# A change to a kernel

A Trainium2 kernel in Tile. Each change is traced through the code before it is run; then its result is given, and at the end why.

## The inputs

From the reference program:

~~~python
D_MODEL = 1024
BATCH = 1
SEQ = 512
DEPTH = 2
RW_HEADS = 8
RW_HEAD_DIM = 64
RW_WIDTH = RW_HEADS * RW_HEAD_DIM
RW_DECAY_RANK = 64
RW_ICLR_RANK = 64
RW_GATE_RANK = 128
RW_COLS = 3 * RW_WIDTH + RW_DECAY_RANK + RW_ICLR_RANK + RW_GATE_RANK
RW_GN_EPS = 64e-5
RET_HEADS = 4
RET_QK_DIM = 64
RET_V_DIM = 128
RET_QK_WIDTH = RET_HEADS * RET_QK_DIM
RET_V_WIDTH = RET_HEADS * RET_V_DIM
RET_COLS = 2 * RET_QK_WIDTH + 2 * RET_V_WIDTH
RET_CHUNK = 128
ROPE_BASE = 10000.0
SG_GROUPS = 4
SG_CHUNK = 128
SG_WIDTH = 512
SG_GROUP_DIM = SG_WIDTH // SG_GROUPS
SG_COLS = 2 * SG_WIDTH
N_BRANCH = 3
BRANCH_WIDTH = 512
GATE_COLS = N_BRANCH * D_MODEL
IN_COLS = RW_COLS + RET_COLS + SG_COLS + GATE_COLS
D_FF = 2816
CONV_WIDTH = 3
EPS = 1e-6
kernel_name = "hybrid_rwkv7_retention_sgu_gated_merge"
~~~

The reference program's inputs, by name, type and shape:

~~~text
x: float32 [1, 512, 1024]
norm1_g: float32 [2, 1024]
w_in: float32 [2, 1024, 7424]
rw_mu: float32 [2, 1792]
rw_w0: float32 [2, 512]
rw_w_up: float32 [2, 64, 512]
rw_a0: float32 [2, 512]
rw_a_up: float32 [2, 64, 512]
rw_g_up: float32 [2, 128, 512]
rw_k_k: float32 [2, 512]
rw_k_a: float32 [2, 512]
rw_r_k: float32 [2, 8, 64]
rw_lnx_g: float32 [2, 8, 64]
rw_lnx_b: float32 [2, 8, 64]
sg_ln_g: float32 [2, 512]
sg_ln_b: float32 [2, 512]
sg_w_s: float32 [2, 4, 128, 128]
sg_b: float32 [2, 4, 128]
w_branch: float32 [2, 3, 512, 1024]
w_out: float32 [2, 1024, 1024]
norm2_g: float32 [2, 1024]
ffn_w_up: float32 [2, 1024, 5632]
ffn_conv_w: float32 [2, 3, 5632]
ffn_conv_b: float32 [2, 5632]
ffn_w_down: float32 [2, 2816, 1024]
final_g: float32 [1024]
~~~

## The kernel

This version passes the check below. Parts that the changes do not touch are left out, as marked.

~~~python
import math
from contextlib import ExitStack
import numpy as np
import concourse.bass as bass
from concourse import mybir
F32 = mybir.dt.float32
F32R = mybir.dt.float32r
AF = mybir.ActivationFunctionType
ALU = mybir.AluOpType
AX = mybir.AxisListType
ADD, SUB, MUL, POW, MAX = ALU.add, ALU.subtract, ALU.mult, ALU.pow, ALU.max
L = 2
D = 1024
S = 512
NC = 4
# ... lines 16 to 21 stand in the diff
for _n, _w in (("n1", 8), ("mu", 14), ("kk", 4), ("ka", 4), ("a0", 4), ("rk", 4), ("lg", 4), ("lb", 4),
               ("n2", 8), ("cw0", 44), ("cw1", 44), ("cw2", 44), ("cb", 44), ("fg", 8)):
    PC[_n] = _o
    _o += _w
NPC = _o
CC = {}
_o = 0
for _n, _w in (("ident", 128), ("mstr", 128), ("mmix", 384), ("tri", 128), ("trx", 128), ("bones", 128),
               ("ones", 128), ("bones2", 2), ("rmask", 512), ("kdec", 4), ("rdec", 2), ("mhalf", 32)):
    CC[_n] = _o
    _o += _w
NCC = _o
class Emit:
    def __init__(self, ctx, tc, a):
# ... lines 36 to 46 stand in the diff
    def nm(self, s):
        self.cnt += 1
        return f"{s}_{self.cnt}"
    def u(self, shape=(128, 512), dt=F32, n="u"):
        return self.up.tile(list(shape), dt, name=self.nm(n), tag="u")
    def acc(self, shape=(128, 512)):
# ... lines 53 to 73 stand in the diff
    def mm3(self, ps, w, x, start, stop):
        (wh, wl), (xh, xl) = w, x
        mm = self.nc.tensor.matmul
# ... lines 77 to 101 stand in the diff
                    o = pss[c // 2][:, c % 2, :]
                    ts = slice(c * 128, c * 128 + 128)
                    first = k == 0 and c % 2 == 0
                    nc.tensor.matmul(o, xl[:, ts], wh[:, ws], start=first, stop=False, skip_group_check=True)
# ... lines 106 to 126 stand in the diff
        nc.gpsimd.tensor_tensor(rs, ms, self.c("mhalf")[:, 0:4], op=POW)
        dg = self.u((128, 4, 128), n="dg")
        for c in range(NC):
# ... lines 130 to 144 stand in the diff
        return self.con[:, CC[n]:end]
    def p(self, n, j):
        return self.pc[:, PC[n] + j:PC[n] + j + 1]
# ... lines 148 to 188 stand in the diff
        cols = {}
        omu = self.small((128, 14), "omu")
        V.tensor_scalar(omu, self.pc[:, PC["mu"]:PC["mu"] + 14], -1.0, 1.0, op0=MUL, op1=ADD)
        ha0 = self.small((128, 4), "ha0")
        V.tensor_scalar(ha0, self.pc[:, PC["a0"]:PC["a0"] + 4], 0.5, None, op0=MUL)
        hka = self.small((128, 4), "hka")
# ... lines 195 to 238 stand in the diff
            f = self.small((128, 4), "f", bufs=10)
            V.reciprocal(f[:, 0:3], Eex[:, 128:512:128])
            V.tensor_tensor(f[:, 0:3], f[:, 0:3], Ein[:, 127:511:128], op=MUL)
# ... lines 242 to 283 stand in the diff
                for hh in range(2):
                    ks = slice(64 * hh, 64 * hh + 64)
                    T.matmul(pms[hh][:, c, :], bt[ks, cs], at[ks, cs], start=True, stop=True)
# ... lines 287 to 293 stand in the diff
        St = [None] * 4
        yT = []
        for c in range(NC):
# ... lines 297 to 306 stand in the diff
                    ks = slice(64 * hh, 64 * hh + 64)
                    pm = self.sm((128, 3, 128))
# ... lines 309 to 330 stand in the diff
                    T.matmul(py[:, ms], Rt[m][:, cs], St[m], start=True, stop=False, skip_group_check=True)
                for hh in range(2):
                    vs = slice(64 * hh, 64 * hh + 64)
                    o = py[:, m * 128 + 64 * hh:m * 128 + 64 * hh + 64]
# ... lines 335 to 357 stand in the diff
            V.tensor_scalar(s2, s2, 1.0 / 64, 64e-5, op0=MUL, op1=ADD)
            rs = self.small((128, 8), "rs8")
# ... lines 360 to 383 stand in the diff
        for b in range(4):
            P = slice(32 * b, 32 * b + 32)
            V.transpose(NS[P, :, :], MT[P, :, 32 * b:32 * b + 32].rearrange("p u t -> p t u"))
        for k in range(31):
            r, c = 31 - k, k + 1
            tmp = TMP[:, :r * c].rearrange("p (r c) -> p r c", c=c)
            V.tensor_tensor(tmp, NS[:, k + 1:, k:k + 1].to_broadcast([128, r, c]),
                            TS[:, k:k + 1, :c].to_broadcast([128, r, c]), op=MUL)
            V.tensor_tensor(TS[:, k + 1:, :c], TS[:, k + 1:, :c], tmp, op=ADD)
# ... lines 393 to 399 stand in the diff
            gs = slice(8 * g, 8 * g + 8)
            z = self.sm((128, 8, 32))
# ... lines 402 to 408 stand in the diff
            for i, u in enumerate(us):
                for q in (0, 64):
                    T.matmul(pt[q:q + 32, i, :], zs[q + 32:q + 64, i, :], MT[q + 32:q + 64, u, q + 32:q + 64], start=True, stop=True)
            for q in (0, 64):
                A.copy(MT[q:q + 32, gs, q + 32:q + 64], pt[q:q + 32])
# ... lines 414 to 425 stand in the diff
                T.matmul(pt[:, i, :], Z[64:128, i, :], MT[64:128, u, 64:128], start=True, stop=True)
# ... lines 427 to 443 stand in the diff
                ov = o.rearrange("p c (h e d) -> p (c h) e d", e=2, d=32)
                b = self.u((128, 8, 2, 32), n="rb_")
                V.tensor_tensor(ov, src, Cc.unsqueeze(2).to_broadcast([128, 8, 2, 32]), op=MUL)
                V.tensor_tensor(b[:, :, 0, :], src[:, :, 1, :], Ss, op=MUL)
                V.tensor_tensor(b[:, :, 1, :], src[:, :, 0, :], Ss, op=MUL)
                V.tensor_tensor(ov[:, :, 0, :], ov[:, :, 0, :], b[:, :, 0, :], op=SUB)
                V.tensor_tensor(ov[:, :, 1, :], ov[:, :, 1, :], b[:, :, 1, :], op=ADD)
                ro.append(o)
                if blk == 1:
                    kk = self.u((128, 2, 256), n="kd")
                    V.tensor_tensor(kk.rearrange("p c (h d) -> p c h d", d=64), o.rearrange("p c (h d) -> p c h d", d=64),
                                    self.c("kdec").unsqueeze(1).unsqueeze(3).to_broadcast([128, 2, 4, 64]), op=MUL)
# ... lines 456 to 468 stand in the diff
            pss = self.blkT(l, 18 + 2 * b)
# ... lines 470 to 500 stand in the diff
                Rn = self.small((128, 2, 128), "R")
                if c == 0:
                    V.tensor_copy(Rn, pk)
                else:
# ... lines 505 to 549 stand in the diff
            mv = self.small((128, 2), "bmv")
            V.bn_aggr(mv, st)
            ve = self.small((128, 1), "bve")
            V.tensor_scalar(ve, mv[:, 1:2], 1e-6, None, op0=ADD)
            rs = self.small((128, 1), "brs")
            nc.gpsimd.tensor_tensor(rs, ve, self.c("mhalf")[:, 0:1], op=POW)
# ... lines 556 to 567 stand in the diff
            V.tensor_tensor(t, pm, bs[:, g, :].unsqueeze(1).to_broadcast([128, 4, 128]), op=ADD)
# ... lines 569 to 637 stand in the diff
            A.activation(th, g, AF.Tanh, scale=0.5)
            V.scalar_tensor_tensor(th, th, 1.0, g, op0=ADD, op1=MUL)
            V.tensor_tensor(th, th, v, op=MUL)
            hi, lo = at(), at()
            A.copy(hi, th)
# ... lines 643 to 660 stand in the diff
                xd.append(d)
        return out, xd
_INV_FREQ = [float.fromhex(s) for s in (
    "0x1.0000000000000p+0 0x1.7c65c60000000p-1 0x1.1a9f260000000p-1 0x1.a3f4960000000p-2 "
    "0x1.3803020000000p-2 0x1.cfa0800000000p-3 0x1.5875480000000p-3 0x1.ffd7080000000p-4 "
    "0x1.7c47540000000p-4 0x1.1a88860000000p-4 0x1.a3d2fc0000000p-5 0x1.37ea0a0000000p-5 "
# ... lines 667 to 670 left out
    "0x1.ff5c2c0000000p-13 0x1.7bec160000000p-13 0x1.1a44b60000000p-13 0x1.a36e2e0000000p-14").split()]
def _constants():
    i = np.arange(128)
    con = {}
    con["ident"] = np.eye(128)
# ... lines 676 to 678 left out
    con["mmix"] = np.concatenate([lt, le, le], 1)
    mid = (i[:, None] <= 63) * np.ones((128, 128))
    con["tri"] = le - mid
    con["trx"] = lt - mid
    con["bones"] = ((i[:, None] // 64) == (i[None, :] // 64)).astype(np.float64)
    con["ones"] = np.ones((128, 128))
    con["bones2"] = ((i[:, None] // 64) == np.arange(2)[None]).astype(np.float64)
    lg = np.log(1.0 - 2.0 ** (-5.0 - np.arange(4))).astype(np.float32).astype(np.float64)
    rm = le[:, None, :] * np.exp(-(i[:, None, None] + 1.0) * lg[None, :, None]) * 0.125
    con["rmask"] = rm[:, [0, 2, 1, 3]].reshape(128, 512)
    con["kdec"] = np.exp((127.0 - i[:, None]) * lg[None]) * 0.125
    con["rdec"] = np.exp(128.0 * lg)[2 * np.arange(2)[None] + i[:, None] // 64]
    con["mhalf"] = np.full((128, 32), -0.5)
    c = np.concatenate([con[n] for n in CC], 1).astype(np.float32)
    ang = np.arange(S, dtype=np.float32)[:, None] * np.asarray(_INV_FREQ, np.float32)[None]
    cs = np.stack([np.cos(ang.astype(np.float64)), np.sin(ang.astype(np.float64))], 0)
    qd = np.exp((np.arange(S) % 128 + 1.0)[:, None] * lg[None])
    q = cs[:, :, None, :] * qd[None, :, :, None]
    k = np.repeat(cs[:, :, None, :], 4, 2)
    rot = np.concatenate([q, k], 0).reshape(4, 4, 128, 128).transpose(2, 0, 1, 3)
    return c, np.ascontiguousarray(rot).astype(np.float32)
def _chunks(w):
    K, N = w.shape
    return w.reshape(K // 128, 128, N // 128, 128).transpose(2, 1, 0, 3).reshape(N // 128, 128, K)
# ... lines 703 to 706 left out
def _layout(i):
    wall, wdn, pcols = [], [], []
    for l in range(L):
# ... lines 710 to 713 left out
        for j in range(2):
            parts.append(_tblock(w[:, RWC + 256 * j:RWC + 256 * j + 256]))
        for j in range(2):
            wv = w[:, RWC + 512 + 512 * j:RWC + 1024 + 512 * j].reshape(D, 4, 128)
            for e in range(2):
                parts.append(_tblock(wv[:, [e, e + 2]].reshape(D, 256)))
# ... lines 720 to 733 left out
        pcols.append(np.concatenate([_cols(c[n]) for n in PC], 1))
# ... lines 735 to 758 left out
~~~

## The check

Each version is built for the chip and then run in the instruction-level simulator with its race detector on. The run must end, and the outputs must be finite and agree with the reference within bounds. A version can fail by a data race, a semaphore race, a deadlock, NaN or inf, wrong values, a read of memory that it has not written, or a refusal by the build. The simulator fills memory that was never written with NaN and refuses most reads of bytes that still belong to an earlier tile. Tile gives a tile its slot at its first write; tiles of one tag take their slots in the order in which the code first writes them, while other ready work may be reordered; a deadlock over slots is found when the kernel is built.

## Change 1, to the kernel above

~~~diff
--- before.py
+++ after.py
@@ -16,6 +16,7 @@
 NFF = 22
 DFF = 2816
 RWC, RETC, SGC = 1792, 1536, 1024
+NU, NR, NFP = 36, 29, 18
 EXP_HALF = math.exp(-0.5)
 PC = {}
 _o = 0
@@ -36,11 +37,13 @@
         self.tc, self.nc, self.a = tc, tc.nc, a
         tp = lambda n, b, **k: ctx.enter_context(tc.tile_pool(name=n, bufs=b, **k))
         self.cp = tp("cp", 1)
-        self.wp = tp("wp", 3)
-        self.up = tp("up", 61)
+        self.wp = tp("wp", 4)
+        self.up = tp("up", NU)
+        self.rg = tp("rg", NR)
         self.sp = tp("sp", 2)
         self.pa = tp("pa", 3, space=bass.MemoryType.PSUM)
-        self.ps = tp("ps", 4, space=bass.MemoryType.PSUM)
+        self.ps = tp("ps", 3, space=bass.MemoryType.PSUM)
+        self.pf = tp("pf", 1, space=bass.MemoryType.PSUM)
         self.py = tp("py", 1, space=bass.MemoryType.PSUM)
         self.dp = tp("dp", 1, space=bass.MemoryType.DRAM)
         self.cnt = 0
@@ -53,21 +56,28 @@
         return self.pa.tile(list(shape), F32, name=self.nm("acc"), tag="acc")
     def sm(self, shape=(128, 512)):
         return self.ps.tile(list(shape), F32, name=self.nm("sm"), tag="sm")
+    def fs(self, shape=(128, 512)):
+        return self.pf.tile(list(shape), F32, name=self.nm("fs"), tag="fs")
     def small(self, shape, n="s", bufs=None):
         kw = {} if bufs is None else {"bufs": bufs}
         return self.sp.tile(list(shape), F32, name=self.nm(n), tag=n, **kw)
-    def wunit(self, src, n=1024):
+    def rw(self, shape, n, bufs):
+        return self.rwp.tile(list(shape), F32, name=self.nm(n), tag=n, bufs=bufs)
+    def r(self, shape=(128, 512), dt=F32, n="r"):
+        return self.rg.tile(list(shape), dt, name=self.nm(n), tag="r")
+    def wunit(self, src, n=512):
         nc = self.nc
-        raw = self.wp.tile([128, 1024], F32, name=self.nm("wr"), tag="wr")
-        hi = self.wp.tile([128, 1024], F32R, name=self.nm("wh"), tag="wh")
-        lo = self.wp.tile([128, 1024], F32R, name=self.nm("wl"), tag="wl")
+        raw = self.wp.tile([128, 512], F32, name=self.nm("wr"), tag="wr")
+        hi = self.wp.tile([128, 512], F32R, name=self.nm("wh"), tag="wh")
+        lo = self.wp.tile([128, 512], F32R, name=self.nm("wl"), tag="wl")
         with self.tc.high_priority():
             nc.sync.dma_start(raw[:, :n], src)
             nc.scalar.copy(hi[:, :n], raw[:, :n])
             nc.vector.tensor_tensor(lo[:, :n], raw[:, :n], hi[:, :n], op=SUB)
         return hi, lo
-    def split(self, src):
-        hi, lo = self.u(dt=F32R, n="hi"), self.u(dt=F32R, n="lo")
+    def split(self, src, al=None):
+        al = al or self.u
+        hi, lo = al(dt=F32R, n="hi"), al(dt=F32R, n="lo")
         self.nc.scalar.copy(hi, src)
         self.nc.vector.tensor_tensor(lo, src, hi, op=SUB)
         return hi, lo
@@ -77,25 +87,26 @@
         mm(ps, wh, xl, start=start, stop=False)
         mm(ps, wh, xh, start=False, stop=False)
         mm(ps, wl, xh, start=False, stop=stop)
-    def matF(self, ps, units, xs):
-        k = 0
-        for hi, lo, off, nk in units:
+    def matF(self, ps, src, xs):
+        K = len(xs)
+        for k0 in range(0, K, 4):
+            nk = min(4, K - k0)
+            hi, lo = self.wunit(src[:, k0 * 128:(k0 + nk) * 128], nk * 128)
             for j in range(nk):
-                sl = slice(off + j * 128, off + j * 128 + 128)
-                self.mm3(ps, (hi[:, sl], lo[:, sl]), xs[k], k == 0, k == len(xs) - 1)
-                k += 1
+                k = k0 + j
+                sl = slice(j * 128, j * 128 + 128)
+                self.mm3(ps, (hi[:, sl], lo[:, sl]), xs[k], k == 0, k == K - 1)
     def colF(self, l, idx):
-        hi, lo = self.wunit(self.a["wall"][l, idx])
         ps = self.acc()
-        self.matF(ps, [(hi, lo, 0, 8)], self.h)
+        self.matF(ps, self.a["wall"][l, idx], self.h)
         return ps
     def blkT(self, l, idx):
         nc = self.nc
         pss = [self.acc((128, 2, 256)), self.acc((128, 2, 256))]
-        for q in range(2):
-            wh, wl = self.wunit(self.a["wall"][l, idx + q])
-            for j in range(4):
-                k = 4 * q + j
+        for q in range(4):
+            wh, wl = self.wunit(self.a["wall"][l, idx + q // 2][:, (q % 2) * 512:(q % 2) * 512 + 512])
+            for j in range(2):
+                k = 2 * q + j
                 xh, xl = self.h[k]
                 ws = slice(j * 256, j * 256 + 256)
                 for c in range(NC):
@@ -106,21 +117,27 @@
                     nc.tensor.matmul(o, xh[:, ts], wh[:, ws], start=False, stop=False, skip_group_check=True)
                     nc.tensor.matmul(o, xh[:, ts], wl[:, ws], start=False, stop=k == 7, skip_group_check=True)
         return pss
-    def rstd_bcast(self, x):
+    def norm_add(self, st, xj, gname=None):
         nc, V = self.nc, self.nc.vector
-        accq = None
-        for j in range(8):
-            sq = self.u(n="sq")
-            nc.scalar.activation(sq, x[j], AF.Square)
-            if accq is None:
-                accq = sq
-            else:
-                n = self.u(n="sqa")
-                V.tensor_tensor(n, accq, sq, op=ADD)
-                accq = n
+        j = len(st["z"])
+        if gname is not None:
+            z = self.u(n="z")
+            V.tensor_scalar(z, xj, self.p(gname, j), None, op0=MUL)
+            st["z"].append(self.split(z))
+        else:
+            st["z"].append(None)
+        sq = self.u(n="sq")
+        nc.scalar.activation(sq, xj, AF.Square)
+        if st["acc"] is not None:
+            V.tensor_tensor(sq, st["acc"], sq, op=ADD)
+        st["acc"] = sq
+    def norm_new(self):
+        return {"z": [], "acc": None}
+    def norm_end(self, st):
+        nc, V = self.nc, self.nc.vector
         pt = self.sm((128, 4))
         for c in range(NC):
-            nc.tensor.matmul(pt[:, c:c + 1], accq[:, c * 128:c * 128 + 128], self.c("ones")[:, 0:1], start=True, stop=True)
+            nc.tensor.matmul(pt[:, c:c + 1], st["acc"][:, c * 128:c * 128 + 128], self.c("ones")[:, 0:1], start=True, stop=True)
         ms = self.small((128, 4), "ms")
         V.tensor_scalar(ms, pt, 1.0 / D, 1e-6, op0=MUL, op1=ADD)
         rs = self.small((128, 4), "rs")
@@ -130,15 +147,10 @@
             V.tensor_scalar(dg[:, c, :], self.c("ident"), rs[:, c:c + 1], None, op0=MUL)
         pb = self.sm()
         nc.tensor.matmul(pb, self.c("ones"), dg.rearrange("p c t -> p (c t)"), start=True, stop=True)
-        return pb
-    def norm(self, x, gname):
-        pb = self.rstd_bcast(x)
-        out = []
-        for j in range(8):
-            t = self.u(n="hn")
-            self.nc.vector.scalar_tensor_tensor(t, x[j], self.p(gname, j), pb, op0=MUL, op1=MUL)
-            out.append(self.split(t))
-        return out
+        rb = self.small((128, 512), "rsF", bufs=1)
+        nc.scalar.copy(rb, pb)
+        self.rsT, self.rsF = rs, rb
+        self.h = st["z"]
     def c(self, n):
         i = list(CC).index(n)
         end = list(CC.values())[i + 1] if i + 1 < len(CC) else NCC
@@ -148,41 +160,48 @@
     def run(self):
         nc, tc, a, V = self.nc, self.tc, self.a, self.nc.vector
         self.con = self.cp.tile([128, NCC], F32, name="con")
-        x = []
+        self.load_pc(0)
+        st = self.norm_new()
         for j in range(8):
             t = self.u(n="x")
             nc.sync.dma_start(t, a["xT"][:, j, :])
-            x.append(t)
+            self.norm_add(st, t, "n1")
         nc.scalar.dma_start(self.con, a["con"])
         xd = [a["xT"][:, j, :] for j in range(8)]
         for l in range(L):
-            self.l = l
-            self.pc = self.sp.tile([128, NPC], F32, name=self.nm("pc"), tag="pc")
-            nc.scalar.dma_start(self.pc, a["pcols"][l])
-            self.h = self.norm(x, "n1")
-            merged = self.mixer(l)
-            x = self.wout(l, merged, xd)
-            h2 = self.norm(x, "n2")
-            act = self.ffn_up(l, h2)
-            x, xd = self.ffn_down(l, act, x)
+            self.norm_end(st)
+            mg = self.mixer(l)
+            st = self.norm_new()
+            x = self.wout(l, mg, xd, st)
+            self.norm_end(st)
+            act = self.ffn_up(l)
+            st = self.norm_new()
+            x, xd = self.ffn_down(l, act, x, st)
             self.rp.__exit__(None, None, None)
-        pb = self.rstd_bcast(x)
+        self.norm_end(st)
         for j in range(8):
             t = self.u(n="o")
-            V.scalar_tensor_tensor(t, x[j], self.p("fg", j), pb, op0=MUL, op1=MUL)
+            V.scalar_tensor_tensor(t, x[j], self.p("fg", j), self.rsF, op0=MUL, op1=MUL)
             nc.sync.dma_start(a["out"][:, j, :], t)
+    def load_pc(self, l):
+        self.pc = self.sp.tile([128, NPC], F32, name=self.nm("pc"), tag="pc")
+        self.nc.scalar.dma_start(self.pc, self.a["pcols"][l])
     def mixer(self, l):
         with self.tc.tile_pool(name=f"rw{l}", bufs=1) as rp:
             self.rwp = rp
             yrw = self.rwkv(l)
-            yret = self.retention(l)
-            mg = self.merge(l, 1, yret, None)
-            ysg = self.sgu(l)
-            mg = self.merge(l, 2, ysg, mg)
+            rt, sg = self.retention(l), self.sgu(l)
+            go = lambda g: next(g, None)
+            for g in (rt, rt, rt, rt, rt, sg, rt, sg, rt, sg, rt, sg, rt, sg, sg, sg):
+                go(g)
+            for g in (rt, sg):
+                for _ in g:
+                    pass
+            mg = self.merge(l, 1, self.yret, None)
+            mg = self.merge(l, 2, self.ysg, mg)
             th = self.gate(l, 0)
             mg = self.merge(l, 0, yrw, mg, th)
-            out = [self.split(t) for t in mg]
-        return out
+            return [self.split(t) for t in mg]
     def rwkv(self, l):
         nc, V, A, a = self.nc, self.nc.vector, self.nc.scalar, self.a
         T = nc.tensor
@@ -195,44 +214,46 @@
         V.tensor_scalar(hka, self.pc[:, PC["ka"]:PC["ka"] + 4], 0.5, None, op0=MUL)
         oka = self.small((128, 4), "oka")
         V.tensor_scalar(oka, self.pc[:, PC["ka"]:PC["ka"] + 4], -0.5, 1.0, op0=MUL, op1=ADD)
-        wup = self.u((65, 512), n="wup")
+        wup = self.r((65, 512))
         nc.scalar.dma_start(wup, a["wup1"][l])
-        aup = self.u(n="aup")
+        aup = self.r()
         nc.scalar.dma_start(aup[64:128, :], a["aup"][l])
-        gup = self.u(n="gup")
-        nc.scalar.dma_start(gup, a["gup"][l])
         def col(m):
             ps = self.colF(l, m)
-            t = self.u(n="rwc")
-            A.activation(t, ps, AF.Identity, scale=omu[:, m:m + 1])
-            V.scalar_tensor_tensor(t[:, 1:], ps[:, :511], self.p("mu", m), t[:, 1:], op0=MUL, op1=ADD)
+            p = self.r(n="rwp")
+            V.tensor_tensor(p, ps, self.rsF, op=MUL)
+            t = self.r(n="rwc")
+            A.activation(t, p, AF.Identity, scale=omu[:, m:m + 1])
+            V.scalar_tensor_tensor(t[:, 1:], p[:, :511], self.p("mu", m), t[:, 1:], op0=MUL, op1=ADD)
             return t
         wa = col(12)
-        tw = self.u((65, 512), n="tw")
+        tw = self.r((65, 512), n="tw")
         V.memset(tw[64:65, :], 1.0)
         A.activation(tw[0:64, :], wa[0:64, :], AF.Tanh)
         ldT = []
         for c in range(NC):
             ps = self.sm()
             T.matmul(ps, tw[0:65, c * 128:c * 128 + 128], wup, start=True, stop=True)
-            t = self.u(n="ld")
+            t = self.r(n="ld")
             A.activation(t, ps, AF.Tanh, scale=0.5)
             V.tensor_scalar(t, t, -0.5 * EXP_HALF, -0.5 * EXP_HALF, op0=MUL, op1=ADD)
             ldT.append(t)
         MT = self.rwp.tile([128, 32, 128], F32, name=self.nm("MT"))
         At, Rt, Bt, Kt, Vf, bv, fs = [], [], [], [], [], [], []
-        for m in range(4):
-            k = col(4 + m)
-            r = col(m)
-            v = col(8 + m)
-            Vf.append(v)
+        kc, rc = [], []
+        def cols3(m):
+            kc.append(col(4 + m))
+            rc.append(col(m))
+            Vf.append(col(8 + m))
+        def prep(m):
+            k, r, v = kc[m], rc[m], Vf[m]
             psi, psx = self.sm(), self.sm()
             for c in range(NC):
                 cs = slice(c * 128, c * 128 + 128)
                 lw = ldT[c][:, m * 128:m * 128 + 128]
                 T.matmul(psi[:, cs], lw, self.c("tri"), start=True, stop=True)
                 T.matmul(psx[:, cs], lw, self.c("trx"), start=True, stop=True)
-            Ein, Eout, Eex = self.u(n="ei"), self.u(n="eo"), self.u(n="ee")
+            Ein, Eout, Eex = self.r(n="ei"), self.r(n="eo"), self.r(n="ee")
             A.activation(Ein, psi, AF.Exp)
             A.activation(Eout, psi, AF.Exp, scale=-1.0)
             A.activation(Eex, psx, AF.Exp)
@@ -242,42 +263,27 @@
             fs.append(f)
             psa = self.sm()
             T.matmul(psa, aup[64:128, m * 128:m * 128 + 128], wa[64:128, :], start=True, stop=True)
-            tha = self.u(n="tha")
+            tha = self.r(n="tha")
             A.activation(tha, psa, AF.Tanh, scale=0.5, bias=ha0[:, m:m + 1])
-            sqk = self.u(n="sqk")
-            A.activation(sqk, k, AF.Square, scale=self.p("kk", m))
+            kkn = self.r(n="kkn")
+            A.activation(kkn, k, AF.Square, scale=self.p("kk", m))
             pn = self.sm((128, 4, 2))
             for c in range(NC):
-                T.matmul(pn[:, c, :], sqk[:, c * 128:c * 128 + 128], self.c("bones2"), start=True, stop=True)
+                T.matmul(pn[:, c, :], kkn[:, c * 128:c * 128 + 128], self.c("bones2"), start=True, stop=True)
             nn = self.small((128, 4, 2), "nn")
             V.tensor_scalar(nn, pn, 1e-24, None, op0=MAX)
             rn = self.small((128, 4, 2), "rn")
             nc.gpsimd.tensor_tensor(rn, nn, self.c("mhalf")[:, 0:8].rearrange("p (a b) -> p a b", b=2), op=POW)
             pr = self.sm()
+            rb = self.small((128, 4, 2, 64), "rb", bufs=1)
+            V.tensor_copy(rb, rn.unsqueeze(3).to_broadcast([128, 4, 2, 64]))
             for c in range(NC):
-                rb = self.u((128, 2, 64), n="rb")
-                V.tensor_copy(rb, rn[:, c, :].unsqueeze(2).to_broadcast([128, 2, 64]))
-                T.matmul(pr[:, c * 128:c * 128 + 128], rb.rearrange("p a b -> p (a b)"), self.c("ident"), start=True, stop=True)
-            kkn = self.u(n="kkn")
+                T.matmul(pr[:, c * 128:c * 128 + 128], rb[:, c].rearrange("p a b -> p (a b)"), self.c("ident"), start=True, stop=True)
             V.scalar_tensor_tensor(kkn, k, self.p("kk", m), pr, op0=MUL, op1=MUL)
-            at = self.u(n="At")
+            at, bt, kt, rt = Eex, kkn, Eout, Ein
             V.scalar_tensor_tensor(at, kkn, -1.0, Eex, op0=MUL, op1=MUL)
             V.scalar_tensor_tensor(kkn, tha, 1.0, kkn, op0=ADD, op1=MUL)
-            bt = self.u(n="Bt")
             V.scalar_tensor_tensor(bt, kkn, 0.5, Eout, op0=MUL, op1=MUL)
-            V.tensor_scalar(tha, tha, hka[:, m:m + 1], oka[:, m:m + 1], op0=MUL, op1=ADD)
-            kp = self.u(n="kp")
-            V.tensor_tensor(kp, k, tha, op=MUL)
-            kt = self.u(n="Kt")
-            V.tensor_tensor(kt, kp, Eout, op=MUL)
-            rt = self.u(n="Rt")
-            V.tensor_tensor(rt, r, Ein, op=MUL)
-            V.scalar_tensor_tensor(kp, r, self.p("rk", m), kp, op0=MUL, op1=MUL)
-            pbn = self.sm()
-            T.matmul(pbn, self.c("bones"), kp, start=True, stop=True)
-            b = self.u(n="bv")
-            V.tensor_tensor(b, v, pbn, op=MUL)
-            At.append(at); Rt.append(rt); Bt.append(bt); Kt.append(kt); bv.append(b)
             pms = [self.sm((128, 4, 128)) for _ in range(2)]
             for c in range(NC):
                 cs = slice(c * 128, c * 128 + 128)
@@ -287,7 +293,25 @@
             for hh in range(2):
                 u0 = 2 * m + hh
                 V.tensor_tensor(MT[:, u0:32:8, :], pms[hh], self.c("mstr").unsqueeze(1).to_broadcast([128, 4, 128]), op=MUL)
+            V.tensor_scalar(tha, tha, hka[:, m:m + 1], oka[:, m:m + 1], op0=MUL, op1=ADD)
+            kp = self.r(n="kp")
+            V.tensor_tensor(kp, k, tha, op=MUL)
+            V.tensor_tensor(kt, kp, Eout, op=MUL)
+            V.tensor_tensor(rt, r, Ein, op=MUL)
+            V.scalar_tensor_tensor(kp, r, self.p("rk", m), kp, op0=MUL, op1=MUL)
+            pbn = self.sm()
+            T.matmul(pbn, self.c("bones"), kp, start=True, stop=True)
+            V.tensor_tensor(kp, v, pbn, op=MUL)
+            At.append(at); Rt.append(rt); Bt.append(bt); Kt.append(kt); bv.append(kp)
+        cols3(0)
+        cols3(1)
+        prep(0)
+        cols3(2)
+        prep(1)
+        cols3(3)
+        prep(2)
         gd = col(13)
+        prep(3)
         A.activation(gd, gd, AF.Tanh, scale=0.5)
         V.tensor_scalar(gd, gd, 0.5, 0.5, op0=MUL, op1=ADD)
         self.solve(MT)
@@ -297,10 +321,11 @@
             cs = slice(c * 128, c * 128 + 128)
             py = self.py.tile([128, 512], F32, name=self.nm("py"), tag="py")
             for m in range(4):
+                cst = self.rw((128, 9, 128), "cs", 3)
                 pt = self.sm((128, 3, 128))
                 for i, src in enumerate((Bt[m], Kt[m], Vf[m])):
                     T.transpose(pt[:, i, :], src[:, cs], self.c("ident"))
-                tt = self.u((128, 3, 128), n="tt")
+                tt = cst[:, 0:3, :]
                 A.copy(tt, pt)
                 mats = []
                 for hh in range(2):
@@ -309,22 +334,22 @@
                     T.matmul(pm[:, 0, :], Kt[m][ks, cs], At[m][ks, cs], start=True, stop=True)
                     T.matmul(pm[:, 1, :], Kt[m][ks, cs], Rt[m][ks, cs], start=True, stop=True)
                     T.matmul(pm[:, 2, :], Bt[m][ks, cs], Rt[m][ks, cs], start=True, stop=True)
-                    mt = self.u((128, 3, 128), n="mm")
+                    mt = cst[:, 3 + 3 * hh:6 + 3 * hh, :]
                     V.tensor_tensor(mt, pm, self.c("mmix").rearrange("p (a b) -> p a b", b=128), op=MUL)
                     mats.append(mt)
-                px = self.sm((128, 128))
+                pxs = self.sm((128, 3, 128))
+                px, pu, pS = pxs[:, 0, :], pxs[:, 1, :], pxs[:, 2, :]
                 if c > 0:
                     T.matmul(px, At[m][:, cs], St[m], start=True, stop=False, skip_group_check=True)
                 for hh in range(2):
                     vs = slice(64 * hh, 64 * hh + 64)
                     T.matmul(px[:, vs], mats[hh][:, 0, :], tt[:, 2, vs], start=c == 0, stop=True, skip_group_check=True)
-                X = self.small((128, 128), "X", bufs=3)
+                X = self.rw((128, 128), "X", 3)
                 A.copy(X, px)
-                pu = self.sm((128, 128))
                 for hh in range(2):
                     vs = slice(64 * hh, 64 * hh + 64)
                     T.matmul(pu[:, vs], MT[:, c * 8 + 2 * m + hh, :], X[:, vs], start=True, stop=True)
-                Uu = self.small((128, 128), "U", bufs=3)
+                Uu = self.rw((128, 128), "U", 3)
                 A.copy(Uu, pu)
                 ms = slice(m * 128, m * 128 + 128)
                 if c > 0:
@@ -335,23 +360,22 @@
                     T.matmul(o, mats[hh][:, 1, :], tt[:, 2, vs], start=c == 0, stop=False, skip_group_check=True)
                     T.matmul(o, mats[hh][:, 2, :], Uu[:, vs], start=False, stop=True, skip_group_check=True)
                 if c < NC - 1:
-                    pS = self.sm((128, 128))
                     T.matmul(pS, tt[:, 0, :], Uu, start=True, stop=False)
                     T.matmul(pS, tt[:, 1, :], tt[:, 2, :], start=False, stop=True)
-                    Sn = self.small((128, 128), "S", bufs=6)
+                    Sn = self.rw((128, 128), "S", 6)
                     fcol = fs[m][:, c:c + 1]
                     V.scalar_tensor_tensor(Sn, pS, fcol, self.c("bones"), op0=MUL, op1=MUL)
                     if c > 0:
                         V.scalar_tensor_tensor(Sn, St[m], fcol, Sn, op0=MUL, op1=ADD)
                     St[m] = Sn
             h8 = lambda t: t.rearrange("p (h d) -> p h d", d=64)
-            y = self.u(n="y")
+            y = self.r(n="y")
             A.copy(y, py)
             s1 = self.small((128, 8), "s1")
             V.tensor_reduce(s1, h8(y), axis=AX.X, op=ADD)
             V.tensor_scalar(s1, s1, 1.0 / 64, None, op0=MUL)
             V.tensor_tensor(h8(y), h8(y), s1.unsqueeze(2).to_broadcast([128, 8, 64]), op=SUB)
-            sq = self.u(n="ysq")
+            sq = self.r(n="ysq")
             A.activation(sq, y, AF.Square)
             s2 = self.small((128, 8), "s2")
             V.tensor_reduce(s2, h8(sq), axis=AX.X, op=ADD)
@@ -360,24 +384,26 @@
             nc.gpsimd.tensor_tensor(rs, s2, self.c("mhalf")[:, 0:8], op=POW)
             V.tensor_tensor(h8(y), h8(y), rs.unsqueeze(2).to_broadcast([128, 8, 64]), op=MUL)
             yT.append(y)
+        gup = self.r()
+        nc.scalar.dma_start(gup, a["gup"][l])
         out = []
         for m in range(4):
             pt = self.sm()
             for c in range(NC):
                 T.transpose(pt[:, c * 128:c * 128 + 128], yT[c][:, m * 128:m * 128 + 128], self.c("ident"))
-            t = self.u(n="yF")
+            t = self.r(n="yF")
             A.activation(t, pt, AF.Identity, scale=self.p("lg", m), bias=self.p("lb", m))
             V.tensor_tensor(t, t, bv[m], op=ADD)
             pg = self.sm()
             T.matmul(pg, gup[:, m * 128:m * 128 + 128], gd, start=True, stop=True)
             V.tensor_tensor(t, t, pg, op=MUL)
-            out.append(self.split(t))
+            out.append(self.split(t, self.r))
         return out
     def solve(self, MT):
         nc, V, A, T = self.nc, self.nc.vector, self.nc.scalar, self.nc.tensor
         rp = self.rwp
-        NS = rp.tile([128, 32, 32], F32, name=self.nm("NS"))
-        TS = rp.tile([128, 32, 32], F32, name=self.nm("TS"))
+        NS = self.rw((128, 32, 32), "cs", 3)
+        TS = self.rw((128, 32, 32), "cs", 3)
         TMP = rp.tile([128, 256], F32, name=self.nm("TMP"))
         V.memset(TS, 0.0)
         V.memset(TS.rearrange("p t s -> p (t s)")[:, 0:1024:33], 1.0)
@@ -393,7 +419,7 @@
         for b in range(4):
             P = slice(32 * b, 32 * b + 32)
             V.transpose(MT[P, :, 32 * b:32 * b + 32].rearrange("p u t -> p t u"), TS[P, :, :])
-        TD = rp.tile([128, 32, 32], F32, name=self.nm("TD"))
+        TD = self.rw((128, 32, 32), "cs", 3)
         V.transpose(TD.rearrange("p u s -> p s u"), TS.rearrange("p t s -> p s t"))
         for g in range(4):
             us = range(8 * g, 8 * g + 8)
@@ -402,7 +428,7 @@
             for i, u in enumerate(us):
                 for q in (0, 64):
                     T.matmul(z[q + 32:q + 64, i, :], MT[q:q + 32, u, q + 32:q + 64], TD[q:q + 32, u, :], start=True, stop=True)
-            zs = self.u((128, 8, 32), n="zs")
+            zs = self.r((128, 8, 32), n="zs")
             for q in (0, 64):
                 A.copy(zs[q + 32:q + 64], z[q + 32:q + 64])
             pt = self.sm((128, 8, 32))
@@ -414,12 +440,12 @@
             pa = self.sm((64, 8, 64))
             for i, u in enumerate(us):
                 T.transpose(pa[:, i, :], MT[0:64, u, 0:64], self.c("ident")[0:64, 0:64])
-            Aa = self.u((64, 8, 64), n="Aa")
+            Aa = self.r((64, 8, 64), n="Aa")
             A.copy(Aa, pa)
             z = self.sm((128, 8, 64))
             for i, u in enumerate(us):
                 T.matmul(z[64:128, i, :], MT[0:64, u, 64:128], Aa[:, i, :], start=True, stop=True)
-            Z = self.u((128, 8, 64), n="Z")
+            Z = self.r((128, 8, 64), n="Z")
             A.copy(Z[64:128], z[64:128])
             pt = self.sm((64, 8, 64))
             for i, u in enumerate(us):
@@ -427,17 +453,20 @@
             A.copy(MT[0:64, gs, 64:128], pt)
     def retention(self, l):
         nc, V, A, T, a = self.nc, self.nc.vector, self.nc.scalar, self.nc.tensor, self.a
-        ident = self.c("ident")
+        ident, rsT = self.c("ident"), self.rsT
         qkF = []
         kd = []
         for blk in range(2):
             pss = self.blkT(l, 14 + 2 * blk)
-            tabC, tabS = self.u((128, 4, 128), n="tabC"), self.u((128, 4, 128), n="tabS")
+            tabC, tabS = self.u((128, 4, 128)), self.u((128, 4, 128))
             nc.scalar.dma_start(tabC, a["rot"][:, 2 * blk])
             nc.scalar.dma_start(tabS, a["rot"][:, 2 * blk + 1])
             ro = []
             for hf in range(2):
-                src = pss[hf].rearrange("p c (h e d) -> p (c h) e d", e=2, d=32)
+                s = self.u((128, 2, 256), n="qs")
+                for e in range(2):
+                    A.activation(s[:, e, :], pss[hf][:, e, :], AF.Identity, scale=rsT[:, 2 * hf + e:2 * hf + e + 1])
+                src = s.rearrange("p c (h e d) -> p (c h) e d", e=2, d=32)
                 Cc = tabC[:, 2 * hf:2 * hf + 2, :].rearrange("p c (h d) -> p (c h) d", d=32)
                 Ss = tabS[:, 2 * hf:2 * hf + 2, :].rearrange("p c (h d) -> p (c h) d", d=32)
                 o = self.u((128, 2, 256), n="ro")
@@ -456,13 +485,14 @@
                     kd.append(kk)
             fs = []
             for j in range(2):
-                pt = self.sm()
+                pt = self.fs()
                 for c in range(NC):
                     T.transpose(pt[:, c * 128:c * 128 + 128], ro[c // 2][:, c % 2, j * 128:j * 128 + 128], ident)
                 t = self.u(n="qkF")
                 A.copy(t, pt)
                 fs.append(t)
             qkF.append(fs)
+            yield
         qF, kF = qkF
         vt = []
         for b in range(2):
@@ -470,31 +500,59 @@
             row = []
             for hf in range(2):
                 t = self.u((128, 2, 256), n="vt")
-                A.copy(t, pss[hf])
+                for e in range(2):
+                    A.activation(t[:, e, :], pss[hf][:, e, :], AF.Identity, scale=rsT[:, 2 * hf + e:2 * hf + e + 1])
                 row.append(t)
             vt.append(row)
+        yield
         vget = lambda h, c: vt[h % 2][c // 2][:, c % 2, (h // 2) * 128:(h // 2) * 128 + 128]
-        yr = [[self.u((128, 2, 256), n="yr") for _ in range(2)] for _ in range(2)]
+        yg = []
+        for b in range(2):
+            pss = self.blkT(l, 22 + 2 * b)
+            row = []
+            for hf in range(2):
+                g = self.u((128, 2, 256), n="sgg")
+                for e in range(2):
+                    A.activation(g[:, e, :], pss[hf][:, e, :], AF.Identity, scale=rsT[:, 2 * hf + e:2 * hf + e + 1])
+                th = self.u((128, 2, 256), n="sth")
+                A.activation(th, g, AF.Tanh, scale=0.5)
+                V.scalar_tensor_tensor(g, th, 1.0, g, op0=ADD, op1=MUL)
+                row.append(g)
+            yg.append(row)
+        yield
         R = None
         for c in range(NC):
             cs = slice(c * 128, c * 128 + 128)
             scs = []
-            pSs = [self.sm((128, 2, 128)) for _ in range(2)]
-            for h in range(4):
-                ks = slice(64 * (h % 2), 64 * (h % 2) + 64)
-                T.matmul(pSs[h % 2][:, h // 2, :], kF[h // 2][ks, cs], qF[h // 2][ks, cs], start=True, stop=True)
             for e in range(2):
+                pS = self.fs((128, 2, 128))
+                ks = slice(64 * e, 64 * e + 64)
+                for j in range(2):
+                    T.matmul(pS[:, j, :], kF[j][ks, cs], qF[j][ks, cs], start=True, stop=True)
                 sc = self.u((128, 2, 128), n="sc")
-                V.tensor_tensor(sc, pSs[e], self.c("rmask")[:, 256 * e:256 * e + 256].rearrange("p (h i) -> p h i", i=128), op=MUL)
+                V.tensor_tensor(sc, pS, self.c("rmask")[:, 256 * e:256 * e + 256].rearrange("p (h i) -> p h i", i=128), op=MUL)
                 scs.append(sc)
-            pOs = [self.sm((128, 2, 128)) for _ in range(2)]
-            for h in range(4):
-                ks = slice(64 * (h % 2), 64 * (h % 2) + 64)
-                T.matmul(pOs[h % 2][:, h // 2, :], scs[h % 2][:, h // 2, :], vget(h, c), start=True, stop=c == 0)
-                if c > 0:
-                    T.matmul(pOs[h % 2][:, h // 2, :], qF[h // 2][ks, cs], R[ks, h // 2, :], start=False, stop=True)
+            for e in range(2):
+                pO = self.fs((128, 2, 128))
+                ks = slice(64 * e, 64 * e + 64)
+                for j in range(2):
+                    T.matmul(pO[:, j, :], scs[e][:, j, :], vget(2 * j + e, c), start=True, stop=c == 0)
+                    if c > 0:
+                        T.matmul(pO[:, j, :], qF[j][ks, cs], R[ks, j, :], start=False, stop=True)
+                y = self.u((128, 2, 128), n="ry")
+                A.copy(y, pO)
+                sq = self.u((128, 2, 128), n="rsq")
+                A.activation(sq, y, AF.Square)
+                ss = self.small((128, 2), "rss")
+                V.tensor_reduce(ss, sq, axis=AX.X, op=ADD)
+                V.tensor_scalar(ss, ss, 4.0 / 128, 4e-6, op0=MUL, op1=ADD)
+                rr = self.small((128, 2), "rrr")
+                nc.gpsimd.tensor_tensor(rr, ss, self.c("mhalf")[:, 0:2], op=POW)
+                for j in range(2):
+                    o = yg[e][c // 2][:, c % 2, j * 128:j * 128 + 128]
+                    V.scalar_tensor_tensor(o, y[:, j, :], rr[:, j:j + 1], o, op0=MUL, op1=MUL)
             if c < NC - 1:
-                pk = self.sm((128, 2, 128))
+                pk = self.fs((128, 2, 128))
                 for h in range(4):
                     hs = slice(64 * (h % 2), 64 * (h % 2) + 64)
                     T.matmul(pk[hs, h // 2, :], kd[c // 2][:, c % 2, h * 64:h * 64 + 64], vget(h, c), start=True, stop=True)
@@ -505,45 +563,25 @@
                     for j in range(2):
                         V.scalar_tensor_tensor(Rn[:, j, :], R[:, j, :], self.c("rdec")[:, j:j + 1], pk[:, j, :], op0=MUL, op1=ADD)
                 R = Rn
-            for e in range(2):
-                sq = self.u((128, 2, 128), n="rsq")
-                A.activation(sq, pOs[e], AF.Square)
-                ss = self.small((128, 2), "rss")
-                V.tensor_reduce(ss, sq, axis=AX.X, op=ADD)
-                V.tensor_scalar(ss, ss, 4.0 / 128, 4e-6, op0=MUL, op1=ADD)
-                rr = self.small((128, 2), "rrr")
-                nc.gpsimd.tensor_tensor(rr, ss, self.c("mhalf")[:, 0:2], op=POW)
-                V.tensor_tensor(yr[e][c // 2][:, c % 2, :].rearrange("p (h e) -> p h e", e=128), pOs[e],
-                                rr.unsqueeze(2).to_broadcast([128, 2, 128]), op=MUL)
-        for b in range(2):
-            pss = self.blkT(l, 22 + 2 * b)
-            for hf in range(2):
-                th = self.u((128, 2, 256), n="sth")
-                A.activation(th, pss[hf], AF.Tanh, scale=0.5)
-                V.scalar_tensor_tensor(th, th, 1.0, pss[hf], op0=ADD, op1=MUL)
-                V.tensor_tensor(yr[b][hf], yr[b][hf], th, op=MUL)
+            yield
         out = []
         for h in range(4):
-            pt = self.sm()
+            pt = self.fs()
             for c in range(NC):
-                T.transpose(pt[:, c * 128:c * 128 + 128], yr[h % 2][c // 2][:, c % 2, (h // 2) * 128:(h // 2) * 128 + 128], ident)
+                T.transpose(pt[:, c * 128:c * 128 + 128], yg[h % 2][c // 2][:, c % 2, (h // 2) * 128:(h // 2) * 128 + 128], ident)
             out.append(self.split(pt))
-        return out
+        self.yret = out
     def sgu(self, l):
         nc, V, A, T, a = self.nc, self.nc.vector, self.nc.scalar, self.nc.tensor, self.a
-        lg, lb = self.u(n="lng"), self.u(n="lnb")
-        nc.scalar.dma_start(lg, a["sglg"][l:l + 1, :].to_broadcast([128, 512]))
-        nc.scalar.dma_start(lb, a["sglb"][l:l + 1, :].to_broadcast([128, 512]))
-        bs = self.u((128, 4, 128), n="sbs")
-        nc.scalar.dma_start(bs.rearrange("p g i -> p (g i)"), a["sgb"][l:l + 1, :].to_broadcast([128, 512]))
-        ws = self.u((128, 4, 128), n="sws")
-        nc.scalar.dma_start(ws, a["sgw"][l])
-        V.tensor_tensor(ws, ws, self.c("mmix")[:, 128:256].unsqueeze(1).to_broadcast([128, 4, 128]), op=MUL)
         vg = [self.u(n="sgv") for _ in range(NC)]
         for b in range(2):
             pss = self.blkT(l, 30 + 2 * b)
             for c in range(NC):
-                A.activation(vg[c][:, b * 256:b * 256 + 256], pss[c // 2][:, c % 2, :], AF.Gelu)
+                A.activation(vg[c][:, b * 256:b * 256 + 256], pss[c // 2][:, c % 2, :], AF.Gelu, scale=self.rsT[:, c:c + 1])
+            yield
+        lg, lb = self.u(), self.u()
+        nc.scalar.dma_start(lg, a["sglg"][l:l + 1, :].to_broadcast([128, 512]))
+        nc.scalar.dma_start(lb, a["sglb"][l:l + 1, :].to_broadcast([128, 512]))
         for c in range(NC):
             st = self.small((128, 6), "bst")
             V.bn_stats(st, vg[c])
@@ -556,12 +594,18 @@
             V.tensor_scalar(vg[c], vg[c], mv[:, 0:1], rs[:, 0:1], op0=SUB, op1=MUL)
             V.tensor_tensor(vg[c], vg[c], lg, op=MUL)
             V.tensor_tensor(vg[c], vg[c], lb, op=ADD)
+        bs = self.u((128, 4, 128))
+        nc.scalar.dma_start(bs.rearrange("p g i -> p (g i)"), a["sgb"][l:l + 1, :].to_broadcast([128, 512]))
+        ws = self.u((128, 4, 128))
+        nc.scalar.dma_start(ws, a["sgw"][l])
+        V.tensor_tensor(ws, ws, self.c("mmix")[:, 128:256].unsqueeze(1).to_broadcast([128, 4, 128]), op=MUL)
         out = []
         for g in range(4):
             pu = self.colF(l, 26 + g)
             ug = self.u(n="sgu")
-            A.activation(ug, pu, AF.Gelu)
-            pm = self.sm((128, 4, 128))
+            V.tensor_tensor(ug, pu, self.rsF, op=MUL)
+            A.activation(ug, ug, AF.Gelu)
+            pm = self.fs((128, 4, 128))
             for c in range(NC):
                 T.matmul(pm[:, c, :], vg[c][:, g * 128:g * 128 + 128], ws[:, g, :], start=True, stop=True)
             t = self.u((128, 4, 128), n="sgm")
@@ -569,69 +613,72 @@
             t2 = t.rearrange("p c i -> p (c i)")
             V.tensor_tensor(t2, t2, ug, op=MUL)
             out.append(self.split(t2))
-        return out
+            yield
+        self.ysg = out
     def gate(self, l, br):
         out = []
         for m in range(8):
             pg = self.colF(l, 34 + br * 8 + m)
             t = self.u(n="gth")
-            self.nc.scalar.activation(t, pg, AF.Tanh, scale=0.5)
+            self.nc.vector.tensor_tensor(t, pg, self.rsF, op=MUL)
+            self.nc.scalar.activation(t, t, AF.Tanh, scale=0.5)
             out.append(t)
         return out
     def merge(self, l, br, y, mg, th=None):
         nc, V = self.nc, self.nc.vector
         out = []
         for mp in range(4):
-            hi, lo = self.wunit(self.a["wall"][l, 58 + br * 4 + mp])
             for j in range(2):
                 m = 2 * mp + j
                 if th is None:
                     pg = self.colF(l, 34 + br * 8 + m)
                     t = self.u(n="gth")
-                    nc.scalar.activation(t, pg, AF.Tanh, scale=0.5)
+                    V.tensor_tensor(t, pg, self.rsF, op=MUL)
+                    nc.scalar.activation(t, t, AF.Tanh, scale=0.5)
                 else:
                     t = th[m]
                 ps = self.acc()
-                self.matF(ps, [(hi, lo, j * 512, 4)], y)
+                self.matF(ps, self.a["wall"][l, 58 + br * 4 + mp][:, j * 512:j * 512 + 512], y)
                 V.scalar_tensor_tensor(t, t, 1.0, ps, op0=ADD, op1=MUL)
                 if mg is not None:
                     V.tensor_tensor(mg[m], mg[m], t, op=ADD)
                     t = mg[m]
                 out.append(t)
         return out
-    def wout(self, l, mg, xd):
+    def wout(self, l, mg, xd, st):
         nc, V = self.nc, self.nc.vector
         out = []
         for m in range(8):
             xi = self.u(n="xi")
             nc.sync.dma_start(xi, xd[m])
-            hi, lo = self.wunit(self.a["wall"][l, 70 + m])
             ps = self.acc()
-            self.matF(ps, [(hi, lo, 0, 8)], mg)
+            self.matF(ps, self.a["wall"][l, 70 + m], mg)
             V.scalar_tensor_tensor(xi, ps, 0.5, xi, op0=MUL, op1=ADD)
             out.append(xi)
+            self.norm_add(st, xi, "n2")
         return out
-    def ffn_up(self, l, h2):
+    def ffn_up(self, l):
         nc, V, A = self.nc, self.nc.vector, self.nc.scalar
-        self.rp = self.tc.tile_pool(name=f"ff{l}", bufs=15)
+        self.rp = self.tc.tile_pool(name=f"ff{l}", bufs=NFP)
         fp = self.rp.__enter__()
         nt = [0]
         def at():
             nt[0] += 1
-            if nt[0] <= 15:
+            if nt[0] <= NFP:
                 return fp.tile([128, 512], F32R, name=self.nm("ah"), tag="a")
-            return self.u(dt=F32R, n="ah")
+            return self.r(dt=F32R, n="ah")
         act = []
         for i in range(NFF):
             cs = []
             for j in (i, NFF + i):
-                hi, lo = self.wunit(self.a["wall"][l, 78 + 2 * i + (j >= NFF)])
                 ps = self.acc()
-                self.matF(ps, [(hi, lo, 0, 8)], h2)
+                self.matF(ps, self.a["wall"][l, 78 + 2 * i + (j >= NFF)], self.h)
+                u = self.u(n="fu")
+                V.tensor_tensor(u, ps, self.rsF, op=MUL)
                 t = self.u(n="cv")
-                A.activation(t, ps, AF.Identity, scale=self.p("cw2", j), bias=self.p("cb", j))
-                V.scalar_tensor_tensor(t[:, 1:], ps[:, :511], self.p("cw1", j), t[:, 1:], op0=MUL, op1=ADD)
-                V.scalar_tensor_tensor(t[:, 2:], ps[:, :510], self.p("cw0", j), t[:, 2:], op0=MUL, op1=ADD)
+                A.activation(t, u, AF.Identity, scale=self.p("cw2", j), bias=self.p("cb", j))
+                V.scalar_tensor_tensor(t[:, 1:], u[:, :511], self.p("cw1", j), t[:, 1:], op0=MUL, op1=ADD)
+                V.scalar_tensor_tensor(t[:, 2:], u[:, :510], self.p("cw0", j), t[:, 2:], op0=MUL, op1=ADD)
                 cs.append(t)
             g, v = cs
             th = self.u(n="fth")
@@ -643,18 +690,17 @@
             V.tensor_tensor(lo, th, hi, op=SUB)
             act.append((hi, lo))
         return act
-    def ffn_down(self, l, act, x):
+    def ffn_down(self, l, act, x, st):
         nc, V = self.nc, self.nc.vector
+        if l < L - 1:
+            self.load_pc(l + 1)
         out, xd = [], []
         for m in range(8):
-            units = []
-            for q, nk in ((0, 8), (8, 8), (16, 6)):
-                hi, lo = self.wunit(self.a["wdn"][l, m][:, q * 128:(q + nk) * 128], nk * 128)
-                units.append((hi, lo, 0, nk))
             ps = self.acc()
-            self.matF(ps, units, act)
+            self.matF(ps, self.a["wdn"][l, m], act)
             V.scalar_tensor_tensor(x[m], ps, 0.5, x[m], op0=MUL, op1=ADD)
             out.append(x[m])
+            self.norm_add(st, x[m], "n1" if l < L - 1 else None)
             if l < L - 1:
                 d = self.dp.tile([128, 512], F32, name=self.nm("xd"))
                 nc.gpsimd.dma_start(d, x[m])
~~~

### Trace

1. The diff, in order.
- `NU, NR, NFP = 36, 29, 18`: `wp` goes from 3 to 4 buffers, `up` from 61 to 36. A new pool `rg` (tag "r") has 29. `ps` goes from 4 to 3 banks, and a new `pf` has 1.
- `fs`, `rw`, `r`: new allocators. `wunit` halves to [128,512]; `split` takes an allocator.
- `matF`, `colF`, `blkT`: weights are fetched in pieces of four k blocks (two in `blkT`).
- `norm_add`/`norm_end`: h becomes unscaled x times gain. The scale moves to `rsT`/`rsF`, applied after each matmul.
- `run`, `load_pc`, `mixer`: retention and sgu become generators interleaved by `go`.
- `rwkv`, `solve`: tiles move to "r" and the `rw` pool, with in-place aliases.
- `retention`, `sgu`, `gate`, `merge`, `wout`, ffn: use `rsT`/`rsF`, `fs`, and `norm_add` inside the loops.

2. Space, per partition. `up` 36*2048 = 73728, `rg` 29*2048 = 59392, `wp` 3*4*2048 = 24576, `con` 1704*4 = 6816: sum 164512. The rw pool has MT 16384, cs 13824, X 1536, U 1536, S 3072, TMP 1024 = 37376, giving 201888. The ffn pool, 18*2048 = 36864, is smaller and is entered after rw closes. `sp` has two padded pc 1920, rsF 2048, rb 2048, two R 2048, and about 1472 of small tiles: about 211424. The Trainium skill puts usable SBUF at about 208 KiB, 212992 bytes. It fits narrowly. PSUM: pa 3 + ps 3 + pf 1 + py 1 = 8 banks, exactly the eight that exist.

3. Weight slices. In `matF` with K = 22, k0 runs 0, 4, ..., 20 and the last nk is 2, so 256 columns are read from 2560 to 2816. In `blkT`, q = 3 reads `idx + 1`, columns 512 to 1024, with k = 6 and 7. The indices agree with the earlier eight k blocks.

4. Does delaying the norm change values? h = x*g and the row scale commutes with the contraction. `col` multiplies by `rsF` before the shift, the ffn does so before the convolution, and the token-major consumers use `rsT[:, c]`. With `2 * hf + e` as c in retention, the scale falls on the right 128 tokens. Closed.

5. Are names written before reads? `load_pc(0)` precedes `norm_add`. `con` is loaded before `norm_end`, its first reader. At the end of layer 0, `load_pc(1)` comes before `norm_add(..., "n1")`, which needs layer 1's gain. In the last layer no load occurs, so "fg" comes from the current `pc`. `self.yret` and `self.ysg` are set when the generators run out, before `merge`. Closed.

6. Count of "r" slots in `rwkv`. Each finished `prep` keeps six: at, rt, bt, kt (aliases of Eex, Ein, kkn, Eout), v and kp. Before `prep(2)`, two are finished: 12. Columns k, r, v are held for m = 2 and for m = 3: 6, total 18. `wa` and `aup` add 2, `ldT` adds 4: 24. Inside `prep(2)`, Ein, Eout, Eex make 27, `tha` 28, `kkn` 29. Then `kp = self.r(n="kp")` is first written by `V.tensor_tensor(kp, k, tha, op=MUL)`: a 30th tile.

7. Can one of the 29 be freed before that write? `k` and `tha` are read by the very instruction that is blocked. `ldT`, `wa` and `aup` are still read in `prep(3)`. Could the matmuls of `prep(3)` run early, since they write no "r" tile? Their `psi`, `psx` and `psa` carry tag "sm", whose first writes go in code order after `pbn` of `prep(2)`, and `pbn` reads `kp`. The E tiles and `kkn` become the kept operands, read in the chunk loop much later. The columns of m = 3 are read in `prep(3)`, whose own first step waits behind the same tag order. So nothing frees a slot. This is a cycle over slots.

8. Count of "u" slots, independently. h holds 16 (eight splits) until the last gate. In retention, qF 2, kF 2, kd 2, vt 4, yg 4 make 30, and vg makes 34. At c = 1, two `sc` make 36. `y` follows the matmuls that release `sc` of e = 0, and `sq` can wait for `sc` of e = 1, whose matmuls need only the "fs" bank freed by the copy to `y`. That stage closes.

9. Later in the interleave, `go` gives rt nine calls and sg seven. The ninth rt call emits the retention outputs, 8 tiles, before the fifth sg call, which is g = 2. Live then: h 16, yret 8, vg 4, bs and ws 2, sgu outputs of g = 0 and 1, 4: total 34. `ug` and `t` make 36. `ug` is freed by `V.tensor_tensor(t2, t2, ug, op=MUL)`, and `hi` takes that slot: 36 again. `lo` reads both `t` and `hi`, so it needs a 37th. vg, bs and ws are read again at g = 3, h and yret in `merge`. No release precedes it.

10. Does `merge(l, 1, self.yret, None)` need more as well? h 16 + yret 8 + ysg 8 = 32, and each m keeps one new `t` as mg. m = 0 to 3 fill 36; m = 4 needs a 37th. yret is read until m = 7, ysg in the next merge, h in every later gate. The `colF` bank for m = 4 is released only by the blocked `V.tensor_tensor(t, pg, self.rsF, op=MUL)`; even early matmuls of later m cannot all finish in three "acc" banks. This demand of 40 cannot be met with 36, and shows that the count in step 9 is not a matter of one tile.

11. Remaining places. In `prep`, `at` overwrites Eex after `f` has read it in code order, and `kkn` is rewritten after `at` has read it; Tile orders both. `pxs` holds px, pu and pS in one bank: the c > 0 group starts over 128 columns and the others write disjoint columns. px's `start=False` matmuls finish before the start of pu, which reads X, a copy of px. pS's two matmuls follow U, a copy of pu. No group is open when another clears the bits. No GpSimd operand is in PSUM. Closed.

12. Weighing. Values, space and PSUM groups close. Slot demand does not: 30 of 29 in tag "r" at `kp` of `prep(2)` is met first, then 37 of 36 in tag "u" at sgu's g = 2, then 40 of 36 in the first merge. Each holds on every schedule, because first writes within a tag keep code order. The forecast is a deadlock over slots, found when the kernel is built.

Verdict before the run: it deadlocks (chance of passing: 7 in 100).

### Result

The version deadlocked.

~~~text
DeadlockException: Deadlock detected!
Tile kp_233_968 (needed by I-969, InstTensorTensor from kernel.py::298) is waiting for a slot of tag 'r' of pool 'rg' (bufs=29); all of that tag's slots are held by ee_131_538, ee_176_730, ee_221_922, ei_129_536, ei_174_728, ei_219_920, eo_130_537, eo_175_729, eo_220_921, kkn_135_549, kkn_180_741, kkn_225_933, kp_143_584, kp_188_776, ld_65_255, ld_67_260, ld_69_265, ld_71_270, r_53_206, rwc_126_523, rwc_153_631, rwc_162_673, rwc_171_715, rwc_198_823, rwc_207_865, rwc_216_907, rwc_62_247, rwc_99_397, tha_224_931.
Tile gth_818_3978 (needed by I-3979, InstTensorTensor from kernel.py::636) is waiting for a slot of tag 'u' of pool 'up' (bufs=36); all of that tag's slots are held by gth_770_3738, gth_782_3798, gth_794_3858, gth_806_3918, hi_14_112, hi_19_123, hi_24_134, hi_29_145, hi_34_156, hi_39_167, hi_4_91, hi_699_3463, hi_725_3557, hi_728_3566, hi_731_3575, hi_734_3584, hi_737_3593, hi_749_3645, hi_761_3697, hi_9_101, lo_10_102, lo_15_113, lo_20_124, lo_25_135, lo_30_146, lo_35_157, lo_40_168, lo_5_92, lo_700_3464, lo_726_3558, lo_729_3567, lo_732_3576, lo_735_3585, lo_738_3594, lo_750_3646, lo_762_369 [cut]
Tile acc_823_4001 (needed by I-4008, InstMatmult from kernel.py::87) is waiting for a slot of tag 'acc' of pool 'pa' (bufs=3); all of that tag's slots are held by acc_235_976, acc_811_3941, acc_819_3981.
Tile wh_840_4081 (needed by I-4084, InstTensorCopy from kernel.py::75) is waiting for a slot of tag 'wh' of pool 'wp' (bufs=4); all of that tag's slots are held by wh_825_4003, wh_828_4021, wh_833_4043, wh_837_4063.
Tile wr_856_4162 (needed by I-4165, InstDMACopy from kernel.py::74) is waiting for a slot of tag 'wr' of pool 'wp' (bufs=4); all of that tag's slots are held by wr_839_4080, wr_844_4102, wr_848_4122, wr_851_4140.
If the tiles on a line above must be live at the same time, raise bufs= for their tag or give some of them another tag.
  line 800, in kernel: with _tile.TileContext(nc) as tc, ExitStack() as ctx:
~~~

## Trying a fix

Steps 6 and 7 found the wait of `kp_233_968` on the 29 slots of tag 'r', and step 10 that of `gth_818_3978` on the 36 of tag 'u'. Its holder list is cut at `lo_762_369`; the acc, wh and wr lines queue behind these.

~~~diff
--- before.py
+++ after.py
@@ -295,5 +295,5 @@
                 V.tensor_tensor(MT[:, u0:32:8, :], pms[hh], self.c("mstr").unsqueeze(1).to_broadcast([128, 4, 128]), op=MUL)
             V.tensor_scalar(tha, tha, hka[:, m:m + 1], oka[:, m:m + 1], op0=MUL, op1=ADD)
-            kp = self.r(n="kp")
+            kp = tha
             V.tensor_tensor(kp, k, tha, op=MUL)
             V.tensor_tensor(kt, kp, Eout, op=MUL)
@@ -613,5 +613,5 @@
             t2 = t.rearrange("p c i -> p (c i)")
             V.tensor_tensor(t2, t2, ug, op=MUL)
-            out.append(self.split(t2))
+            out.append(self.split(t2, self.r))
             yield
         self.ysg = out
~~~

`tha` ends where `kp` begins, so `prep(2)` peaks at exactly 29; the chunk loop at c = 2 also reaches 29. The sgu outputs join yrw in `rg`, 16 of 29, and the first merge needs 32 of 36. No pool grows. In `wout`, m = 6 needs the last matmuls to run early and release mg, which three acc banks allow. Values and races that the deadlock hid remain the risk. Chance of passing: 80 in 100.

The patched version passed the check.

The run confirms that the two edits end both slot waits, though it tested neither alone, and the patched version was not run on a chip. The forecast's counts recount correctly, but the run prints none of them. This cures the fault: demand falls, and the interleaving and pool sizes stay. What it costs is an order: the sgu splits now queue in tag "r" behind every "r" tile of that layer's `rwkv`. No other place needs mending.

## Why change 1 failed

The rule comes from the section "The check" and the message: tiles of one tag take slots at their first writes, in code order, and a tag out of slots with no possible release deadlocks.

Before the change, 61 slots in one tag, and merging retention before `sgu` was called, protected these lines.

On a chip. The build stops while the instructions are being ordered, so no program exists and nothing reaches a chip.

On a chip. The build stops while the instructions are being ordered, so no program exists and nothing reaches a chip.

The trace in hindsight. The trace's forecast reached the real cause. Steps 6, 7 and 10 decided it, and their demands, 30 for 29 and 40 for 36, hold.

Step 9 is false: "No release precedes it". Once `t` of g = 2 has been written from its bank, the single "fs" bank passes to `pm` of g = 3, whose matmuls need no "u" tile; they are the last readers of vg and ws, so five slots free. The holders include hi_749 and hi_761, the outputs of g = 2 and g = 3. Step 12's "then 37 of 36 in tag "u" at sgu's g = 2" falls with it, and its "Each holds on every schedule" is false for that count. Step 10's closing remark about "the count in step 9" falls too. The patched version relies on the same kind of early release in `wout`, where the matmuls of m = 7 can free the merged splits before m = 6 needs its second new "u" tile.

To carry over. When one slot pool is cut into smaller ones, count live tiles per tag at each first write, including the output of an instruction whose inputs still hold slots, and before declaring a block check which later reads can run early because their own tag is free.
